# A change to a kernel

A Trainium2 kernel in raw Bass. Each change is traced through the code before it is run; then its result is given, and at the end why.

## The inputs

From the reference program:

~~~python
D_MODEL = 1024
BATCH = 1
SEQ = 256
DEPTH = 1
N_META = 16
CONV_CH = D_MODEL
CONV_WIDTH = 31
RET_HEADS = 4
RET_DK = 256
RET_DV = 512
RET_CHUNK = 128
ROPE_BASE = 10000.0
COLS_CONV = 2 * CONV_CH
COLS_Q = RET_HEADS * RET_DK
COLS_K = RET_HEADS * RET_DK
COLS_V = RET_HEADS * RET_DV
COLS_G = RET_HEADS * RET_DV
COLS_GATE = 2 * D_MODEL
PROJ_COLS = COLS_CONV + COLS_Q + COLS_K + COLS_V + COLS_G + COLS_GATE
N_EXPERTS = 32
TOP_K = 4
D_EXPERT = D_MODEL
SWIGLU_LIMIT = 7.0
SWIGLU_ALPHA = 1.702
EXPERT_BLOCK = 128
EPS = 1e-5
kernel_name = "hybrid_conv_retention_moe_block"
_drawn_inputs = setup_inputs
def setup_inputs(seed: int = 0) -> dict:
    key = jax.random.key(seed)
    ks = jax.random.split(key, 24)
    f32 = jnp.float32
    nrm = lambda k, shape, scale: jax.random.normal(k, shape, f32) * scale
    gain = lambda k, shape: 1.0 + 0.02 * jax.random.normal(k, shape, f32)
    return {
        "x": jax.random.normal(ks[0], (BATCH, SEQ, D_MODEL), f32),
        "meta_tokens": nrm(ks[1], (N_META, D_MODEL), 1.0),
        "norm_mix_w": gain(ks[2], (DEPTH, D_MODEL)),
        "w_in": nrm(ks[3], (DEPTH, D_MODEL, PROJ_COLS), D_MODEL ** -0.5),
        "conv_dw_w": nrm(ks[4], (DEPTH, CONV_WIDTH, CONV_CH), CONV_WIDTH ** -0.5),
        "conv_dw_b": nrm(ks[5], (DEPTH, CONV_CH), 0.02),
        "conv_ln_w": gain(ks[6], (DEPTH, CONV_CH)),
        "conv_ln_b": nrm(ks[7], (DEPTH, CONV_CH), 0.02),
        "w_conv_out": nrm(ks[8], (DEPTH, CONV_CH, D_MODEL), CONV_CH ** -0.5),
        "b_conv_out": nrm(ks[9], (DEPTH, D_MODEL), 0.02),
        "ret_gn_w": gain(ks[10], (DEPTH, RET_HEADS * RET_DV)),
        "w_ret_out": nrm(ks[11], (DEPTH, RET_HEADS * RET_DV, D_MODEL), (RET_HEADS * RET_DV) ** -0.5),
        "w_mix_out": nrm(ks[12], (DEPTH, D_MODEL, D_MODEL), D_MODEL ** -0.5),
        "norm_ffn_w": gain(ks[13], (DEPTH, D_MODEL)),
        "w_router": nrm(ks[14], (DEPTH, D_MODEL, N_EXPERTS), D_MODEL ** -0.5),
        "b_router": nrm(ks[15], (DEPTH, N_EXPERTS), 0.01),
        "w_gate_up": nrm(ks[16], (DEPTH, N_EXPERTS, D_MODEL, 2 * D_EXPERT), D_MODEL ** -0.5),
        "b_gate_up": nrm(ks[17], (DEPTH, N_EXPERTS, 2 * D_EXPERT), 0.02),
        "w_down": nrm(ks[18], (DEPTH, N_EXPERTS, D_EXPERT, D_MODEL), D_EXPERT ** -0.5),
        "b_down": nrm(ks[19], (DEPTH, N_EXPERTS, D_MODEL), 0.02),
        "norm_final_w": gain(ks[20], (D_MODEL,)),
    }
def setup_inputs(seed=0):
    import zlib
    import numpy as np
    out = dict(_drawn_inputs(seed))
    spreads = {}
    factors = {'b_gate_up': 5.497, 'b_down': 6.367, 'norm_final_w': 2.958}
    for name, (base, spread) in spreads.items():
        noise = np.random.default_rng([zlib.crc32(name.encode()), seed]).standard_normal(out[name].shape)
        drawn = base * np.exp(spread * noise) if base else spread * noise
        out[name] = __import__('jax').numpy.asarray(drawn.astype(out[name].dtype))
    for name, factor in factors.items():
        out[name] = (out[name] * factor).astype(out[name].dtype)
    return out
~~~

## The kernel

This version passes the check below. Parts that the changes do not touch are left out, as marked.

~~~python
from contextlib import ExitStack
import concourse.bass as bass
from concourse import mybir
F32 = mybir.dt.float32
I32 = mybir.dt.int32
U32 = mybir.dt.uint32
R32 = mybir.dt.float32r
BF16 = mybir.dt.bfloat16
ALU = mybir.AluOpType
ACT = mybir.ActivationFunctionType
AX_X = mybir.AxisListType.X
P = 128
D = 1024
KC = D // P
META = 16
REAL = 256
TT = REAL // P
TALL = META + REAL
TAPS = 31
PADL = TAPS - 1 - META
HEADS = 4
DK = 256
# ... lines 23 to 34 stand in the diff
EPS = 1e-5
LIMIT = 7.0
# ... lines 37 to 41 left out
        self.eng, self.sem, self.base, self.n = eng, sem, 0, 0
# ... lines 43 to 45 left out
    def wait(self, back=0):
# ... lines 47 to 53 left out
def build_block(nc, a, out):
    with ExitStack() as ctx:
        def sb(name, shape, dt=F32):
            return ctx.enter_context(nc.sbuf_tensor(name, shape, dt))
        def sem(name):
            return ctx.enter_context(nc.semaphore(name))
        pb = ctx.enter_context(nc.psum_tensor("pb", [P, 8, 512], F32))
        ring = sb("ring", [P, 6, KC, UNIT])
# ... lines 62 to 65 left out
        ubuf = sb("ubuf", [P, KC * (PADL + TALL)])
        scratch = sb("scratch", [P, 11268])
        whi = sb("whi", [P, HS, HW], R32)
        wlo = sb("wlo", [P, HS, HW], R32)
        bias3 = sb("bias3", [P, 3 * D], BF16)
        pick_e = sb("pick_e", [P, SLOTS], BF16)
        eid = sb("eid", [P, SLOTS])
        par = sb("par", [P, NPAR])
        ident = sb("ident", [P, P])
        ones = sb("ones", [P, P])
        before = sb("before", [P, P])
        iota_s = sb("iota_s", [P, SLOTS])
# ... lines 78 to 81 left out
        stat = sb("stat", [P, 24])
        wt = sb("wt", [P, 32, 2])
        topi = sb("topi", [P, TT, 8], U32)
        onehot = sb("onehot", [P, TT, SLOTS], BF16)
        table = sb("table", [1, MAXB + 1], I32)
        nblocks = sb("nblocks", [1, 2], I32)
# ... lines 88 to 90 left out
        upad = ubuf[:, :].rearrange("p (a b) -> p a b", a=KC)
        yret = ubuf[:, 0:KC * REAL].rearrange("p (a b) -> p a b", a=KC)
        pair_at = [0]
        def pair_of(rows, n):
            views = [parts[0:rows, pair_at[0] + c * n:pair_at[0] + (c + 1) * n] for c in range(2)]
# ... lines 96 to 107 stand in the diff
            n = 1
            for s in shape:
                n *= s
            v = flat[:, at[0]:at[0] + n]
# ... lines 112 to 137 left out
        junk1 = dflat[:, 5 * D + 384:6 * D + 384]
        sq = flat[:, 0:KC * REAL].rearrange("p (a b) -> p a b", a=KC)
        sga = rT[:, 0:KC, :]
        sgb = rT[:, KC:2 * KC, :]
        rflat = rT[:, :, :].rearrange("p a b -> p (a b)")
# ... lines 143 to 154 stand in the diff
        lg, mask, gdense, slot = (tmp(TT, NE) for _ in range(4))
        top, topf, gate4 = tmp(TT, 8), tmp(TT, TOPK), tmp(TT, TOPK)
        assert at[0] <= 4096
        xres = flat[:, 4096:4096 + TT * D].rearrange("p (a b) -> p a b", a=TT)
        x3 = flat[:, 8192:8192 + PARTS * TT * D // 2].bitcast(BF16).rearrange("p (q a b) -> p q a b", q=PARTS, a=TT)
# ... lines 160 to 167 left out
        e_in = [sem(f"e_in{s}") for s in range(6)]
# ... lines 169 to 188 left out
            sem(n) for n in ("yr_done", "sga_done", "sgb_done", "gb_done", "vm_done", "merged"))
# ... lines 190 to 223 stand in the diff
        RET = ((4, 5), (2, 5), (0, 9), (4, 6))
        GATES = ((2, 6), (0, 10), (4, 7), (2, 7))
        CONV = ((0, 11), (4, 8))
        MIX = ((2, 8), (4, 9))
# ... lines 228 to 235 stand in the diff
            def load(s, src, u):
                cols_ = slice(u * UNIT, u * UNIT + UNIT) if isinstance(u, int) else bass.ds(u * UNIT, UNIT)
                sp.dma_start(ring[:, s, :, :], src[:, :, cols_]).then_inc(landed[s], 16)
            xr = a["x"][0].rearrange("(t p) n -> p t n", p=P)
            sp.dma_start(hm[0:META, :], a["meta_tokens"]).then_inc(meta_in, 16)
            sp.dma_start(hx[:, 0, :], xr[:, 0, :]).then_inc(x_in, 16)
            sp.dma_start(wmb, a["norm_mix_w"][0:1, :].to_broadcast([P, D])).then_inc(wmb_in, 16)
            sp.dma_start(hx[:, 1, :], xr[:, 1, :]).then_inc(x_in, 16)
# ... lines 244 to 256 left out
            sp.wait_ge(m_lop, 16)
            load(1, w_in, U_G + 1)
            with sp.Fori(0, HEADS - 1) as h:
                sp.wait_ge(m_lop, 6 * h + 18)
                load(2, w_in, h + (U_Q + 1))
                sp.wait_ge(m_lop, 6 * h + 20)
                load(3, w_in, h + (U_K + 1))
                sp.wait_ge(m_lov, 6 * h + 2)
                load(4, w_in, 2 * h + (U_V + 2))
                sp.wait_ge(m_lov, 6 * h + 4)
                load(5, w_in, 2 * h + (U_V + 3))
                sp.wait_ge(m_lov, 6 * h + 6)
# ... lines 269 to 281 stand in the diff
                    load(slots + c, srcs[c], units[c])
# ... lines 283 to 292 left out
            pair(CONV[1][0], (w_co, w_co), (2, 3), 46, 44)
# ... lines 294 to 334 stand in the diff
                sp.dma_start(outr[:, t, :], osb[:, t, :]).then_inc(out_in, 16)
            sp.wait_ge(out_in, 16 * TT)
        @block.gpsimd
        def _(pool):
            pool.memset(ident[:, :], 0.0).then_inc(consts, 1)
            pool.memset(ones[:, :], 1.0).then_inc(consts, 1)
            pool.memset(before[:, :], 1.0).then_inc(consts, 1)
# ... lines 342 to 360 left out
            for t in range(3):
                rows = META if t == 2 else P
# ... lines 363 to 386 left out
            def head(h, last):
# ... lines 388 to 407 left out
                rsqrt(stat[:, 18:20], stat[:, 16:18], 2).then_inc(gp_done, 1)
# ... lines 409 to 414 left out
            rsqrt(stat[:, 18:20], stat[:, 16:18], TT).then_inc(lnp_done, 1)
            for g in range(UC):
                m_low(GATES[g][0] + 1, 1, 2 * (M_GATES + 2 * g) + 3)
            for t in range(TT):
                pool.wait_ge(vr_done, 4 + t)
# ... lines 420 to 440 stand in the diff
        @block.tensor
        def _(pe):
            def copyT(o, i, n):
                return pe.transpose(o, i, ident[0:n, 0:n])
# ... lines 445 to 580 left out
            for t in range(TT):
# ... lines 582 to 584 left out
                                    start=(k == 0), stop=(k == KC - 1))
# ... lines 586 to 595 stand in the diff
                    for n in range(PARTS * TT):
# ... lines 597 to 640 stand in the diff
            gather()
            pe.wait_ge(h2_done, 4)
            for t in range(TT):
                for c in range(2):
                    pe.matmul(pb[:, 2 * t + c, :], ident[:, :], hx[:, t, c * 512:(c + 1) * 512],
# ... lines 646 to 704 stand in the diff
            rows = {0: a["conv_dw_w"][0].rearrange("w (c p) -> (w c) p", p=P)}
            sc.dma_start(prow[:, 0, :], rows[0][0:P, :]).then_inc(par_in, 16)
            sc.dma_start(prow[0:TAPS * KC - P, 1, :], rows[0][P:TAPS * KC, :]).then_inc(par_in, 16)
# ... lines 708 to 711 left out
            for t in range(3):
# ... lines 713 to 719 left out
                sc.activation(junk1[0:rows_, :], hm[0:META, :] if t == 2 else hx[:, t, :], ACT.Square,
                              accum_out=stat[0:rows_, t:t + 1]).then_inc(sq_done, 1)
# ... lines 722 to 838 left out
            for t in range(TT):
                sc.wait_ge(xn_done, 4 + t)
                sc.activation(x3[:, 0, t, :], xn2[:, t, :], ACT.Copy).then_inc(x3_rdy, 1)
            for t in range(TT):
                sc.wait_ge(x2t, t + 1)
                sc.activation(xn2T[:, :, t * P:(t + 1) * P],
                              pb[:, 4 + 2 * t:6 + 2 * t, :].rearrange("p b (k n) -> p (b k) n", n=P),
                              ACT.Copy).then_inc(x2e, 1)
            sc.wait_ge(xr_rdy, 1)
            sc.activation(x3[:, 1, :, :], xres[:, :, :], ACT.Copy).then_inc(x3_rdy, 1)
            for t in range(TT):
                sc.wait_ge(shift_done, t + 1)
# ... lines 851 to 907 stand in the diff
                    sc.wait_ge(sq_done, 5 + t)
                sc.activation(junk2, pb[:, 2 * t:2 * t + 2, :].rearrange("p a b -> p (a b)"), ACT.Square,
                              accum_out=stat[:, t:t + 1]).then_inc(sq_done, 1)
        @block.vector
        def _(dve):
            def variance(t, rows, n):
                dve.wait_ge(sq_done, n)
                dve.tensor_scalar(stat[0:rows, 3 + t:4 + t], stat[0:rows, t:t + 1], 1.0 / D, EPS, ALU.mult,
                                  ALU.add).then_inc(vr_done, 1)
            dve.memset(bias3[3 * NE:P, :], 0.0).then_inc(zeroed, 1)
# ... lines 918 to 922 left out
            for t in range(3):
                rows = META if t == 2 else P
# ... lines 925 to 928 left out
            for t in range(3):
                dve.wait_ge(colse, t + 1)
                if t < 2:
                    src = pb[:, 4 + 2 * t:6 + 2 * t, :].rearrange("p b (k n) -> p (b k) n", n=P)
                    tok = slice(META + t * P, META + (t + 1) * P)
                else:
                    src = pb[:, 1, 0:KC * META].rearrange("p (k n) -> p k n", n=META)
# ... lines 936 to 1124 left out
            half = MAXB // 2
# ... lines 1126 to 1132 left out
            dve.memset(table[0:1, 0:1], 0).then_inc(table_done, 1)
            dve.tensor_copy(table[0:1, 1:MAXB + 1], tabf[0:1, :]).then_inc(table_done, 1)
            dve.tensor_scalar(nblocks[:, 1:2], pend[0:1, NE - 1:NE], -1.0, None, ALU.add).then_inc(table_done, 1)
            dve.tensor_copy(nblocks[:, 0:1], pend[0:1, NE - 1:NE]).then_inc(table_done, 1)
# ... lines 1137 to 1151 stand in the diff
                do(dve.tensor_scalar(gate4[:, t, :], gate4[:, t, :], stat[:, 12 + t:13 + t], None, ALU.mult))
                do(dve.tensor_tensor(hot4[:, t], hot4[:, t], gate4[:, t, :].rearrange("p (k o) -> p k o", o=1)
# ... lines 1154 to 1232 stand in the diff
                dve.wait_ge(pow_done, 6 + t)
                dve.scalar_tensor_tensor(out=osb[:, t, :], in0=pb[:, 2 * t:2 * t + 2, :].rearrange("p a b -> p (a b)"),
                                         scalar=stat[:, 6 + t:7 + t], in1=nwb[:, 1, :], op0=ALU.mult,
                                         op1=ALU.mult).then_inc(out_rdy, 1)
NAMES = ["x", "meta_tokens", "norm_mix_w", "w_in", "conv_dw_w", "conv_dw_b", "conv_ln_w", "conv_ln_b", "w_conv_out",
         "b_conv_out", "ret_gn_w", "w_ret_out", "w_mix_out", "norm_ffn_w", "w_router", "b_router", "w_gate_up",
         "b_gate_up", "w_down", "b_down", "norm_final_w"]
def shape_tables():
# ... lines 1241 to 1243 left out
    ang = (inv[:, None] * np.arange(TALL, dtype=f)[None, :]).astype(f)
    lg = np.log1p(-np.exp2(-5.0 - np.arange(HEADS)))
    n = np.arange(TALL)[None, :] - np.arange(P)[:, None]
    dec = np.where(n[:, None, :] >= 0, np.exp(lg[None, :, None] * np.maximum(n, 0)[:, None, :]), 0.0) * DK ** -0.5
# ... lines 1248 to 1253 stand in the diff
    from concourse.bass_utils import run_bass_kernel_spmd as run
# ... lines 1255 to 1261 stand in the diff
    out = nc.dram_tensor("out_0", (1, REAL, D), F32, kind="ExternalOutput").ap()
    build_block(nc, aps, out)
    return run(nc, [arrays], core_ids=[0]).results[0]["out_0"]
~~~

## The check

Each version is built for the chip and then run in the instruction-level simulator with its race detector on. The run must end, and the outputs must be finite and agree with the reference within bounds. A version can fail by a data race, a semaphore race, a deadlock, NaN or inf, wrong values, a read of memory that it has not written, or a refusal by the build. The simulator fills memory that was never written with NaN and refuses most reads of bytes that still belong to an earlier tile.

## Change 1, to the kernel above

~~~diff
--- before.py
+++ after.py
@@ -23,12 +23,12 @@
 DV = 512
 VC = DV // P
 UNIT = 256
+HID = 512
 NE = 32
 TOPK = 4
 SLOTS = 64
 MAXB = 48
-STEPS = D // UNIT
-HALVES = 6
+LOADS = 12
 HW = KC * UNIT // 2
 HS = 4
 PARTS = 3
@@ -96,12 +96,11 @@
             pair_at[0] += 2 * n
             return views
         nhi, nlo = (v.rearrange("p (k n) -> p k n", k=KC) for v in pair_of(P, KC * TALL))
-        pair_at[0] = 0
-        xhi, xlo = (v.rearrange("p (k n) -> p k n", k=KC) for v in pair_of(P, KC * SLOTS))
-        ahi, alo = (v.rearrange("p (k n) -> p k n", k=2) for v in pair_of(P, 2 * SLOTS))
-        yhi, ylo = pair_of(SLOTS, D)
-        gslot = stat[0:SLOTS, 21:22]
-        hotT = pair_of(SLOTS, REAL)[0]
+        gslot = stat[:, 21:22]
+        xT = ubuf[:, 0:512].rearrange("p (k n) -> p k n", k=KC)
+        actT = ubuf[:, 512:1024].rearrange("p (s c n) -> p s c n", s=2, c=4)
+        ysb = ubuf[:, 1024:1536]
+        hotT = ubuf[:, 1536:1536 + REAL]
         flat = scratch[:, :]
         at = [0]
         def tmp(*shape):
@@ -143,12 +142,12 @@
         lnd = flat[:, KC * REAL:(KC + 1) * REAL].rearrange("p (t n) -> p t n", t=TT)
         brows = rflat[0:3 * NE, 0:3 * D]
         gatehot = flat[:, 0:TT * SLOTS].rearrange("p (a b) -> p a b", a=TT)
-        hg = flat[0:SLOTS, 256:256 + UNIT]
-        hu = flat[0:SLOTS, 512:512 + UNIT]
-        sig = flat[0:SLOTS, 768:768 + UNIT]
-        act = flat[0:SLOTS, 1024:1024 + UNIT]
-        gates = flat[0:SLOTS, 1280:1280 + REAL]
+        hg = flat[0:SLOTS, 256:256 + HID]
+        hu = flat[0:SLOTS, 768:768 + HID]
+        sig = flat[0:SLOTS, 1280:1280 + HID]
+        gates = flat[:, 1792:1792 + REAL]
         pick = flat[:, 2048:3072]
+        act = pick[0:SLOTS, :].rearrange("p (s n) -> p s n", s=2)
         at[0] = 3072
         wr = tmp(KC, NE)
         brb, nblk, pend = tmp(NE), tmp(NE), tmp(NE)
@@ -190,34 +189,26 @@
         h2_done, x2t, x2e, lgt, route = sem("h2_done"), sem("x2t"), sem("x2e"), sem("lgt"), sem("route")
         shift_done, wt_done, route_step = sem("shift_done"), sem("wt_done"), sem("route_step")
         exp_done, rank_done, table_done = sem("exp_done"), sem("rank_done"), sem("table_done")
+        rank_step = sem("rank_step")
         w_used = sem("w_used")
-        hi_done = sem("hi_done")
-        lo_v, lo_p = sem("lo_v"), sem("lo_p")
         lgt_read = sem("lgt_read")
+        hid_done = sem("hid_done")
         min_rdy, clip_rdy, sig_rdy, prod_rdy, act_rdy = (
             sem(n) for n in ("min_rdy", "clip_rdy", "sig_rdy", "prod_rdy", "act_rdy"))
-        turned, ahi_rdy, alo_rdy = sem("turned"), sem("ahi_rdy"), sem("alo_rdy")
-        yhi_rdy, ylo_rdy, ght_done, gslot_rdy, hotT_rdy = (
-            sem(n) for n in ("yhi_rdy", "ylo_rdy", "ght_done", "gslot_rdy", "hotT_rdy"))
-        hot_rdy, gathered, xhi_rdy, xlo_rdy = sem("hot_rdy"), sem("gathered"), sem("xhi_rdy"), sem("xlo_rdy")
-        gh_rdy, sel_rdy, slot_step = sem("gh_rdy"), sem("sel_rdy"), sem("slot_step")
+        turned, at_rdy = sem("turned"), sem("at_rdy")
+        down_done, y_rdy, scat_done = sem("down_done"), sem("y_rdy"), sem("scat_done")
+        ght_done, gslot_rdy, hotT_rdy = sem("ght_done"), sem("gslot_rdy"), sem("hotT_rdy")
+        hot_rdy, gathered, xt_rdy = sem("hot_rdy"), sem("gathered"), sem("xt_rdy")
+        gh_rdy, sel_rdy, sel_used, slot_step = sem("gh_rdy"), sem("sel_rdy"), sem("sel_used"), sem("slot_step")
         zeroed, x3_rdy, xr_rdy, b3_step = sem("zeroed"), sem("x3_rdy"), sem("xr_rdy"), sem("b3_step")
         acc_done, fin, out_rdy, out_in = sem("acc_done"), sem("fin"), sem("out_rdy"), sem("out_in")
         w_in = a["w_in"][0].rearrange("(k p) n -> p k n", p=P)
         w_co = a["w_conv_out"][0].rearrange("(k p) n -> p k n", p=P)
         w_ro = a["w_ret_out"][0].rearrange("(k p) n -> p k n", p=P)
         w_mo = a["w_mix_out"][0].rearrange("(k p) n -> p k n", p=P)
-        w_gu = a["w_gate_up"][0]
-        w_dn = a["w_down"][0]
-        LAST = slice(0, HW // 2)
-        def gate_src(e, q, up):
-            c0 = (D if up else 0) + q * UNIT
-            return w_gu[bass.ds(e, 1), :, c0:c0 + UNIT].rearrange("o (k p) n -> p (o k) n", p=P)
-        def down_src(e, q):
-            return w_dn[bass.ds(e, 1), q * UNIT:(q + 1) * UNIT, :].rearrange("o (k p) n -> p (o k) n", p=P)
-        def lo_count(b, k):
-            q, h = divmod(k, HALVES)
-            return 20 * b + (5 * q + h + 1) if h < 4 else 8 * b + (2 * q + h - 3)
+        w_gu, w_dn = a["w_gate_up"], a["w_down"]
+        def expert_src(e, of, i):
+            return of[bass.ds(e, 1), i, :, :].rearrange("o p n -> p (o n)")
         UC = D // UNIT
         U_A, U_B = 0, UC
         U_Q, U_K, U_V, U_G, U_GA, U_GB = 2 * UC, 3 * UC, 4 * UC, 6 * UC, 8 * UC, 9 * UC
@@ -228,8 +219,8 @@
         M_HEADS, M_GATES = 2 * UC, 2 * UC + 6 * HEADS
         def m_raw(s, c):
             return ring[:, s, :, :].rearrange("p a b -> p (a b)")[:, c * HW:(c + 1) * HW]
-        def raw_half(k):
-            return ring[:, k // 2 % 6, :, :].rearrange("p a b -> p (a b)")[:, k % 2 * HW:(k % 2 + 1) * HW]
+        def unit_at(n):
+            return ring[:, n % 6, :, :].rearrange("p a b -> p (a b)").rearrange("p (k n) -> p k n", k=2)
         block = ctx.enter_context(nc.Block())
         @block.sync
         def _(sp):
@@ -269,13 +260,8 @@
                 load(0, w_in, 2 * h + (U_G + 2))
                 sp.wait_ge(m_lop, 6 * h + 22)
                 load(1, w_in, 2 * h + (U_G + 3))
-            def unit(e_prev, e, j):
-                q, kind = divmod(j, 3)
-                dst = ring[:, j % 6, :, :]
-                if kind == 2:
-                    dst = dst.rearrange("p a b -> p (a b)").rearrange("p (a b) -> p a b", a=2)
-                src = gate_src(e, q, kind) if kind < 2 else down_src(e if q else e_prev, q - 1 if q else STEPS - 1)
-                sp.dma_start(dst, src).then_inc(e_in[j % 6], 16)
+            def unit(n, e, of, i):
+                sp.dma_start(ring[:, n % 6, :, :].rearrange("p a b -> p (a b)"), expert_src(e, of, i)).then_inc(e_in[n % 6], 16)
             def pair(slots, srcs, units, full_a, full_b):
                 for c in range(2):
                     sp.wait_ge(a_full if c == 0 or not full_b else b_full, full_b if c and full_b else full_a)
@@ -294,41 +280,44 @@
             pair(MIX[0][0], (w_mo, w_mo), (0, 1), 48, 46)
             sp.wait_ge(a_full, 50)
             sp.wait_ge(b_full, 48)
-            unit(0, 0, 0)
-            unit(0, 0, 1)
+            unit(0, 0, w_gu, 0)
+            unit(1, 0, w_gu, 1)
             pair(MIX[1][0], (w_mo, w_mo), (2, 3), 52, 50)
             sp.dma_start(wr, a["w_router"][0].rearrange("(k p) n -> p k n", p=P)).then_inc(rout_in, 16)
             sp.dma_start(brb, a["b_router"][0:1, :].to_broadcast([P, NE])).then_inc(rout_in, 16)
             sp.dma_start(nwb[:, 0, :], a["norm_ffn_w"][0:1, :].to_broadcast([P, D])).then_inc(nwb_in, 16)
             sp.dma_start(nwb[:, 1, :], a["norm_final_w"].rearrange("(o n) -> o n", o=1)[0:1, :]
                          .to_broadcast([P, D])).then_inc(nwb_in, 16)
-            def slot_free(b, j):
-                k = 2 * (j - 6) + 1
-                if j % 3 == 2:
-                    sp.wait_ge(w_used, 24 * b + (HS + k + 1))
-                else:
-                    sp.wait_ge(lo_v, lo_count(b, k))
             sp.wait_ge(a_full, 54)
-            unit(0, 0, 2)
-            unit(0, 0, 3)
+            unit(2, 0, w_gu, 2)
+            unit(3, 0, w_gu, 3)
             sp.wait_ge(b_full, 52)
-            unit(0, 0, 4)
-            unit(0, 0, 5)
+            unit(4, 0, w_gu, 4)
+            unit(5, 0, w_gu, 5)
             sp.wait_ge(table_done, 4)
             nb = sp.value_load(nblocks[0:1, 0:1], min_val=NE, max_val=MAXB - 1)
             before_last = sp.value_load(nblocks[0:1, 1:2], min_val=NE - 1, max_val=MAXB - 2)
+            def reload(b, i, e, of, j):
+                sp.wait_ge(w_used, LOADS * b + (i - 1))
+                unit(4 + i, e, of, j)
             with sp.Fori(0, before_last) as b:
                 e0 = sp.value_load(table[0:1, bass.ds(b + 1, 1)], min_val=0, max_val=NE - 1)
                 e1 = sp.value_load(table[0:1, bass.ds(b + 2, 1)], min_val=0, max_val=NE - 1)
-                for j in range(6, 18):
-                    slot_free(b, j)
-                    unit(e0, e0 if j < 12 else e1, j % 12)
+                for i in (2, 3):
+                    reload(b, i, e0, w_gu, 4 + i)
+                for i in (4, 5):
+                    reload(b, i, e0, w_dn, i - 4)
+                for i in (6, 7, 8, 9):
+                    reload(b, i, e1, w_gu, i - 6)
+                for i in (10, 11):
+                    reload(b, i, e0, w_dn, i - 8)
+                for i in (12, 13):
+                    reload(b, i, e1, w_gu, i - 8)
             el = sp.value_load(table[0:1, bass.ds(nb, 1)], min_val=0, max_val=NE - 1)
-            for j in range(6, 12):
-                slot_free(before_last, j)
-                unit(el, el, j)
-            slot_free(before_last, 14)
-            unit(el, el, 2)
+            for i in (2, 3):
+                reload(before_last, i, el, w_gu, 4 + i)
+            for i in (4, 5, 6, 7):
+                reload(before_last, i, el, w_dn, i - 4)
             outr = out[0].rearrange("(t p) n -> p t n", p=P)
             for t in range(TT):
                 sp.wait_ge(out_rdy, t + 1)
@@ -420,21 +409,6 @@
                 rsqrt(stat[:, 6 + t:7 + t], stat[:, 3 + t:4 + t], 1).then_inc(pow_done, 1)
             pool.wait_ge(x3_rdy, TT + 1)
             pool.tensor_tensor(xres[:, :, :], xres[:, :, :], x3[:, 1, :, :], ALU.subtract).then_inc(xr_rdy, 1)
-            pool.wait_ge(table_done, 4)
-            nb = pool.value_load(nblocks[0:1, 0:1], min_val=NE, max_val=MAXB - 1)
-            def low(b, k):
-                cols_ = slice(HW // 2, HW) if k % HALVES == 5 else slice(0, HW)
-                pool.wait_ge(hi_done, 24 * b + (k + 1))
-                pool.tensor_tensor(wlo[:, k % HS, cols_], raw_half(k)[:, cols_], whi[:, k % HS, cols_].bitcast(F32),
-                                   ALU.subtract).then_inc(lo_p, 1)
-            with pool.Fori(0, nb) as b:
-                for k in range(STEPS * HALVES):
-                    if k % HALVES > 3:
-                        low(b, k)
-            for c, cols_ in enumerate((slice(0, HW), slice(HW // 2, HW))):
-                pool.wait_ge(hi_done, 24 * nb + (c + 1))
-                pool.tensor_tensor(wlo[:, c, cols_], raw_half(4 + c)[:, cols_], whi[:, c, cols_].bitcast(F32),
-                                   ALU.subtract).then_inc(lo_p, 1)
             for t in range(TT):
                 pool.wait_ge(vr_done, 6 + t)
                 rsqrt(stat[:, 6 + t:7 + t], stat[:, 3 + t:4 + t], 1).then_inc(pow_done, 1)
@@ -586,10 +560,10 @@
                 ins.then_inc(lgt, 1)
             pe.wait_ge(route, 2)
             pe.wait_ge(lgt_read, 2)
-            pe.matmul(pb[:, 6, 0:NE], before[:, :], mask[:, 0, :], start=True, stop=True).then_inc(w_used, 1)
-            pe.matmul(pb[:, 6, NE:2 * NE], before[:, :], mask[:, 1, :], start=True, stop=False).then_inc(w_used, 1)
-            pe.matmul(pb[:, 6, NE:2 * NE], ones[:, :], mask[:, 0, :], start=False, stop=True).then_inc(w_used, 1)
-            pe.matmul(pb[:, 6, 2 * NE:3 * NE], ones[:, :], mask[:, 0, :], start=True, stop=False).then_inc(w_used, 1)
+            pe.matmul(pb[:, 6, 0:NE], before[:, :], mask[:, 0, :], start=True, stop=True).then_inc(rank_step, 1)
+            pe.matmul(pb[:, 6, NE:2 * NE], before[:, :], mask[:, 1, :], start=True, stop=False).then_inc(rank_step, 1)
+            pe.matmul(pb[:, 6, NE:2 * NE], ones[:, :], mask[:, 0, :], start=False, stop=True).then_inc(rank_step, 1)
+            pe.matmul(pb[:, 6, 2 * NE:3 * NE], ones[:, :], mask[:, 0, :], start=True, stop=False).then_inc(rank_step, 1)
             pe.matmul(pb[:, 6, 2 * NE:3 * NE], ones[:, :], mask[:, 1, :], start=False, stop=True).then_inc(rank_done, 1)
             def gather():
                 for k in range(KC):
@@ -597,44 +571,61 @@
                         ins = pe.matmul(pb[:, 7, k * SLOTS:(k + 1) * SLOTS], x3[:, n % PARTS, n // PARTS, k * P:(k + 1) * P],
                                         onehot[:, n // PARTS, :], start=(n == 0), stop=(n == PARTS * TT - 1))
                 ins.then_inc(gathered, 1)
-            def split_product(pairs, stop):
-                ins = None
-                for m, (x, y) in enumerate(((0, 0), (0, 1), (1, 0))):
-                    for o, st, mv in pairs:
-                        ins = pe.matmul(o, st[x], mv[y], start=False, stop=(stop and m == 2), skip_group_check=True)
+            def loaded(n, turn):
+                pe.wait_ge(e_in[n % 6], 32 * turn + 16 * (1 + n // 6))
+            def hidden(s, n0, turn, n=None):
+                bank = 4 + s
+                if n is not None:
+                    pe.wait_ge(min_rdy, n)
+                    pe.wait_ge(clip_rdy, n)
+                for u in range(2):
+                    pe.matmul(pb[u * SLOTS:(u + 1) * SLOTS, bank, :], pick_e[:, :],
+                              bias3[:, u * D + s * HID:u * D + (s + 1) * HID],
+                              start=True, stop=False, skip_group_check=True)
+                for i in range(4):
+                    loaded(n0 + i, turn)
+                    w = unit_at(n0 + i)
+                    for k in range(2):
+                        for u in range(2):
+                            ins = pe.matmul(pb[u * SLOTS:(u + 1) * SLOTS, bank, :], xT[:, 2 * i + k, :],
+                                            w[:, k, u * HID:(u + 1) * HID], start=False,
+                                            stop=(i == 3 and k == 1), skip_group_check=True)
+                    ins.then_inc(w_used, 1)
+            def turn_act(s, n):
+                pe.wait_ge(act_rdy, n)
+                for c in range(4):
+                    ins = pe.transpose(pb[:, 7, c * SLOTS:(c + 1) * SLOTS], act[:, s, c * P:(c + 1) * P],
+                                       ident[0:SLOTS, 0:SLOTS])
+                ins.then_inc(turned, 1)
+            def down(s, n0, turn):
+                for i in range(2):
+                    loaded(n0 + i, turn)
+                    w = unit_at(n0 + i)
+                    for k in range(2):
+                        for c in range(2):
+                            ins = pe.matmul(pb[c * SLOTS:(c + 1) * SLOTS, 6, :], actT[:, s, 2 * i + k, :],
+                                            w[:, k, c * HID:(c + 1) * HID], start=False,
+                                            stop=(s == 1 and i == 1 and k == 1), skip_group_check=True)
+                    ins.then_inc(w_used, 1)
                 return ins
-            def low_ready(b, k):
-                pe.wait_ge(lo_v if k % HALVES < 4 else lo_p, lo_count(b, k))
-            def hidden(b, k, stop):
-                up = k % HALVES // 2
-                low_ready(b, k)
-                for r in range(KC // 2):
-                    c = k % 2 * (KC // 2) + r
-                    mv = [w[:, k % HS, r * UNIT:(r + 1) * UNIT] for w in (whi, wlo)]
-                    ins = split_product([(pb[0:SLOTS, 4, up * UNIT:(up + 1) * UNIT], (xhi[:, c, :], xlo[:, c, :]), mv)],
-                                        stop and r == KC // 2 - 1)
-                ins.then_inc(w_used, 1)
-            def down(k, stop):
-                st = (ahi[:, k % 2, :], alo[:, k % 2, :])
-                split_product([(pb[0:SLOTS, 5 + c, :], st, [w[:, k % HS, c * 512:(c + 1) * 512] for w in (whi, wlo)])
-                               for c in range(2)], stop).then_inc(w_used, 1)
-            def turn_act(n):
-                pe.wait_ge(act_rdy, n + 1)
+            def down_bias():
                 for c in range(2):
-                    ins = pe.matmul(pb[:, 7, c * SLOTS:(c + 1) * SLOTS], act[:, c * P:(c + 1) * P],
-                                    ident[0:SLOTS, 0:SLOTS], start=True, stop=True)
-                ins.then_inc(turned, 1)
+                    ins = pe.matmul(pb[c * SLOTS:(c + 1) * SLOTS, 6, :], pick_e[:, :],
+                                    bias3[:, 2 * D + c * HID:2 * D + (c + 1) * HID],
+                                    start=True, stop=False, skip_group_check=True)
+                ins.then_inc(sel_used, 1)
             def turn_gates():
                 for t in range(TT):
-                    ins = pe.matmul(pb[0:SLOTS, 7, t * P:(t + 1) * P], gatehot[:, t, :], ident[:, :],
-                                    start=True, stop=True)
+                    for c in range(2):
+                        ins = pe.matmul(pb[c * SLOTS:(c + 1) * SLOTS, 7, t * P:(t + 1) * P], gatehot[:, t, :], ident[:, :],
+                                        start=True, stop=True, skip_group_check=True)
                 ins.then_inc(ght_done, 1)
             def scatter(stop):
                 for t in range(TT):
-                    for n in range(4):
-                        c, part = n // 2, (yhi, ylo)[n % 2]
-                        ins = pe.matmul(pb[:, 2 * t + c, :], hotT[:, t * P:(t + 1) * P], part[:, c * 512:(c + 1) * 512],
-                                        start=False, stop=stop and n % 2 == 1, skip_group_check=True)
+                    for c in range(2):
+                        rows = slice(c * SLOTS, (c + 1) * SLOTS)
+                        ins = pe.matmul(pb[:, 2 * t + c, :], hotT[rows, t * P:(t + 1) * P], ysb[rows, :],
+                                        start=False, stop=stop, skip_group_check=True)
                 return ins
             pe.wait_ge(x3_rdy, TT + PARTS - 1)
             pe.wait_ge(hot_rdy, 2)
@@ -646,59 +637,41 @@
                               start=True, stop=False, skip_group_check=True)
             pe.wait_ge(b3_step, 6)
             pe.wait_ge(zeroed, 1)
-            pe.wait_ge(gh_rdy, 1)
-            pe.wait_ge(xlo_rdy, 1)
-            turn_gates()
             pe.wait_ge(table_done, 4)
-            nb = pe.value_load(nblocks[0:1, 0:1], min_val=NE, max_val=MAXB - 1)
-            with pe.Fori(0, nb) as b:
-                for q in range(STEPS):
-                    k = q * HALVES
-                    if q == 0:
-                        pe.wait_ge(xlo_rdy, b + 1)
-                        pe.wait_ge(sel_rdy, b + 1)
-                    pe.wait_ge(clip_rdy, 4 * b + (q + 1))
-                    pe.matmul(pb[0:SLOTS, 4, :], pick_e[:, :],
-                              bias3[:, 0:2 * D].rearrange("p (u n) -> p u n", u=2)[:, :, q * UNIT:(q + 1) * UNIT],
-                              start=True, stop=False, skip_group_check=True)
-                    hidden(b, k, False)
-                    hidden(b, k + 1, True)
-                    if q == 0:
-                        pe.wait_ge(hotT_rdy, b + 1)
-                    turn_act(4 * b + (q + 1))
-                    hidden(b, k + 2, False)
-                    hidden(b, k + 3, True)
-                    if q == 3:
-                        pe.wait_ge(hot_rdy, 2 * b + 4)
-                        pe.wait_ge(alo_rdy, 4 * b + (q + 1))
-                        gather()
-                        pe.wait_ge(hotT_rdy, b + 1)
-                        pe.wait_ge(ylo_rdy, b + 1)
-                        scatter(False)
-                    pe.wait_ge(alo_rdy, 4 * b + (q + 1))
-                    if q == 1:
-                        pe.wait_ge(ylo_rdy, b + 1)
-                        for c in range(2):
-                            pe.matmul(pb[0:SLOTS, 5 + c, :], pick_e[:, :], bias3[:, 2 * D + c * 512:2 * D + (c + 1) * 512],
-                                      start=True, stop=False, skip_group_check=True)
-                    low_ready(b, k + 4)
-                    down(k + 4, False)
-                    pe.wait_ge(lo_v, 20 * b + (5 * q + 5))
-                    low_ready(b, k + 5)
-                    down(k + 5, q == 0)
-                    if q == 3:
-                        pe.wait_ge(gh_rdy, 2 * b + 3)
-                        pe.wait_ge(xlo_rdy, b + 2)
-                        turn_gates()
-            pe.wait_ge(hotT_rdy, nb + 1)
-            turn_act(4 * nb + 1)
-            pe.wait_ge(alo_rdy, 4 * nb + 1)
-            pe.wait_ge(lo_p, 8 * nb + 1)
-            down(4, False)
-            pe.wait_ge(lo_v, 20 * nb + 1)
-            pe.wait_ge(lo_p, 8 * nb + 2)
-            down(5, True)
-            pe.wait_ge(ylo_rdy, nb + 1)
+            last = pe.value_load(nblocks[0:1, 1:2], min_val=NE - 1, max_val=MAXB - 2)
+            pe.wait_ge(xt_rdy, 1)
+            pe.wait_ge(sel_rdy, 1)
+            hidden(0, 0, 0)
+            def first_half(b, more):
+                hidden(1, 4, b, 2 * b + 1)
+                if more:
+                    pe.wait_ge(hot_rdy, 2 * b + 4)
+                    gather()
+                pe.wait_ge(hotT_rdy, b + 1)
+                pe.wait_ge(y_rdy, b + 1)
+                scatter(False).then_inc(scat_done, 1)
+                if more:
+                    pe.wait_ge(xt_rdy, b + 2)
+                turn_act(0, 2 * b + 1)
+                down_bias()
+                pe.wait_ge(at_rdy, 2 * b + 1)
+                down(0, 8, b)
+                pe.wait_ge(gh_rdy, 2 * b + 2)
+                turn_gates()
+            def second_half(b, n0):
+                pe.wait_ge(gslot_rdy, b + 1)
+                turn_act(1, 2 * b + 2)
+                pe.wait_ge(at_rdy, 2 * b + 2)
+                down(1, n0, b)
+            with pe.Fori(0, last) as b:
+                first_half(b, True)
+                pe.wait_ge(sel_rdy, b + 2)
+                hidden(0, 10, b, 2 * b + 2)
+                second_half(b, 14)
+            first_half(last, False)
+            second_half(last, 10)
+            pe.wait_ge(hotT_rdy, last + 2)
+            pe.wait_ge(y_rdy, last + 2)
             scatter(True).then_inc(acc_done, 1)
         @block.scalar
         def _(sc):
@@ -851,57 +824,38 @@
                 sc.activation(gate4[:, t, :], gate4[:, t, :], ACT.Exp, accum_out=stat[:, 10 + t:11 + t]).then_inc(exp_done, 1)
             sc.wait_ge(xr_rdy, 2)
             sc.activation(x3[:, 2, :, :], xres[:, :, :], ACT.Copy).then_inc(x3_rdy, 1)
-            def tokens(n):
-                sc.wait_ge(gathered, n)
-                sc.activation(xhi[:, :, :], pb[:, 7, :].rearrange("p (k n) -> p k n", n=SLOTS), ACT.Copy).then_inc(xhi_rdy, 1)
-            tokens(1)
             sc.wait_ge(table_done, 4)
-            nb = sc.value_load(nblocks[0:1, 0:1], min_val=NE, max_val=MAXB - 1)
-            def high(b, k):
-                if k % 2 == 0:
-                    sc.wait_ge(e_in[k // 2 % 6], 32 * b + 16 * (1 + k // 12))
-                sc.wait_ge(w_used, 24 * b + (k + 1))
-                sc.activation(whi[:, k % HS, :], raw_half(k), ACT.Copy).then_inc(hi_done, 1)
+            last = sc.value_load(nblocks[0:1, 1:2], min_val=NE - 1, max_val=MAXB - 2)
             def sigmoid(n):
-                sc.wait_ge(min_rdy, n)
+                sc.wait_ge(min_rdy, n + 1)
                 sc.activation(sig, hg, ACT.Sigmoid, scale=ALPHA).then_inc(sig_rdy, 1)
-            def act_high(n):
+            def act_turned(s, n):
                 sc.wait_ge(turned, n)
-                sc.activation(ahi[:, :, :], pb[:, 7, 0:2 * SLOTS].rearrange("p (k n) -> p k n", n=SLOTS),
-                              ACT.Copy).then_inc(ahi_rdy, 1)
-            def slot_gates(n):
-                sc.wait_ge(ght_done, n)
-                sc.activation(gates, pb[0:SLOTS, 7, 0:REAL], ACT.Copy, accum_out=gslot).then_inc(gslot_rdy, 1)
-            def out_high(b):
-                sc.wait_ge(w_used, 24 * b + (HS + 6))
-                sc.activation(yhi[:, :], pb[0:SLOTS, 5:7, :].rearrange("p a b -> p (a b)"), ACT.Copy, scale=gslot).then_inc(yhi_rdy, 1)
-            with sc.Fori(0, nb) as b:
+                sc.activation(actT[:, s, :, :], pb[:, 7, 0:4 * SLOTS].rearrange("p (c n) -> p c n", n=SLOTS),
+                              ACT.Copy).then_inc(at_rdy, 1)
+            def slot_gates(b):
+                sc.wait_ge(ght_done, b + 1)
+                sc.wait_ge(hotT_rdy, b + 1)
+                sc.activation(gates, pb[:, 7, 0:REAL], ACT.Copy, accum_out=gslot).then_inc(gslot_rdy, 1)
+            def weigh(b, used):
+                sc.wait_ge(w_used, used)
+                sc.wait_ge(scat_done, b + 1)
+                sc.wait_ge(gslot_rdy, b + 1)
+                sc.activation(ysb, pb[:, 6, :], ACT.Copy, scale=gslot).then_inc(y_rdy, 1)
+            sigmoid(1)
+            with sc.Fori(0, last) as b:
                 sc.activation(stat[:, 20:21], mhalf[:, :], ACT.Sigmoid)
-                for q in range(STEPS):
-                    k = q * HALVES
-                    high(b, k)
-                    sigmoid(4 * b + (q + 1))
-                    high(b, k + 1)
-                    if q == 0:
-                        slot_gates(b + 1)
-                    high(b, k + 2)
-                    if q == 1:
-                        out_high(b)
-                    high(b, k + 3)
-                    high(b, k + 4)
-                    act_high(4 * b + (q + 1))
-                    high(b, k + 5)
-                    if q == 3:
-                        tokens(b + 2)
-            sigmoid(4 * nb + 1)
-            slot_gates(nb + 1)
-            act_high(4 * nb + 1)
-            sc.wait_ge(e_in[2], 32 * nb + 16)
-            for k in (4, 5):
-                sc.wait_ge(w_used, 24 * nb + (k - 3))
-                sc.activation(whi[:, k % HS, :], raw_half(k), ACT.Copy).then_inc(hi_done, 1)
-            sc.wait_ge(w_used, 24 * nb + (HS + 2))
-            sc.activation(yhi[:, :], pb[0:SLOTS, 5:7, :].rearrange("p a b -> p (a b)"), ACT.Copy, scale=gslot).then_inc(yhi_rdy, 1)
+                sigmoid(2 * b + 2)
+                act_turned(0, 2 * b + 1)
+                slot_gates(b)
+                act_turned(1, 2 * b + 2)
+                sigmoid(2 * b + 3)
+                weigh(b, LOADS * b + 16)
+            sigmoid(2 * last + 2)
+            act_turned(0, 2 * last + 1)
+            slot_gates(last)
+            act_turned(1, 2 * last + 2)
+            weigh(last, LOADS * last + 12)
             sc.wait_ge(acc_done, 1)
             for t in range(TT):
                 if t:
@@ -1137,15 +1091,17 @@
             def pick_rows(b):
                 col = tabf[:, b:b + 1] if isinstance(b, int) else tabf[:, bass.ds(b, 1)]
                 dve.tensor_scalar(pick_e[:, :], eid[:, :], col, None, ALU.is_equal).then_inc(sel_rdy, 1)
-            def tokens_low(n):
-                dve.wait_ge(xhi_rdy, n)
-                dve.tensor_tensor(xlo[:, :, :], pb[:, 7, :].rearrange("p (k n) -> p k n", n=SLOTS),
-                                  xhi[:, :, :].bitcast(F32), ALU.subtract).then_inc(xlo_rdy, 1)
-            dve.memset(gatehot[:, :, :], 0.0).then_inc(gh_rdy, 1)
-            dve.memset(act, 0.0).then_inc(act_rdy, 1)
+            def tokens(n):
+                dve.wait_ge(gathered, n)
+                dve.tensor_copy(xT, pb[:, 7, :].rearrange("p (k n) -> p k n", n=SLOTS)).then_inc(xt_rdy, 1)
             dve.wait_ge(eid_in, 16)
             pick_rows(0)
-            tokens_low(1)
+            dve.wait_ge(gathered, 1)
+            dve.memset(hg, 0.0).then_inc(min_rdy, 1)
+            dve.memset(hu, 0.0).then_inc(clip_rdy, 1)
+            tokens(1)
+            dve.memset(ysb, 0.0).then_inc(y_rdy, 1)
+            dve.memset(hotT, 0.0).then_inc(hotT_rdy, 1)
             for t in range(TT):
                 dve.wait_ge(exp_done, t + 1)
                 do(dve.reciprocal(stat[:, 12 + t:13 + t], stat[:, 10 + t:11 + t]))
@@ -1154,79 +1110,50 @@
                                      .to_broadcast([P, TOPK, NE]), ALU.mult))
                 do(dve.tensor_reduce(gdense[:, t, :], hot4[:, t].rearrange("p k e -> p e k"), AX_X, ALU.add))
             dve.wait_ge(table_done, 4)
-            nb = dve.value_load(nblocks[0:1, 0:1], min_val=NE, max_val=MAXB - 1)
-            def low(b, k):
-                dve.wait_ge(hi_done, 24 * b + (k + 1))
-                dve.tensor_tensor(wlo[:, k % HS, :], raw_half(k), whi[:, k % HS, :].bitcast(F32),
-                                  ALU.subtract).then_inc(lo_v, 1)
-            def last_low(b, k):
-                dve.wait_ge(hi_done, 24 * b + (k + 1))
-                dve.tensor_tensor(wlo[:, k % HS, LAST], raw_half(k)[:, LAST], whi[:, k % HS, LAST].bitcast(F32),
-                                  ALU.subtract).then_inc(lo_v, 1)
-            def activate(n, used, half=None):
+            last = dve.value_load(nblocks[0:1, 1:2], min_val=NE - 1, max_val=MAXB - 2)
+            def gate_rows(n, e):
+                for t in range(TT):
+                    dve.tensor_scalar(gatehot[:, t, :], iota_s[:, :], slot[:, t, e:e + 1] if isinstance(e, int) else slot[:, t, bass.ds(e, 1)],
+                                      gdense[:, t, e:e + 1] if isinstance(e, int) else gdense[:, t, bass.ds(e, 1)],
+                                      ALU.is_equal, ALU.mult).then_inc(gh_rdy, 1)
+                dve.wait_ge(gh_rdy, 2 * n + 2)
+            def next_rows(n, e):
+                dve.wait_ge(hot_rdy, 2 * n)
+                dve.tensor_scalar(iota_s[:, :], iota_s[:, :], float(SLOTS), None, ALU.add).then_inc(slot_step, 1)
+                dve.wait_ge(slot_step, n)
+                for t in range(TT):
+                    dve.tensor_scalar(onehot[:, t, :], iota_s[:, :], slot[:, t, bass.ds(e, 1)], None,
+                                      ALU.is_equal).then_inc(hot_rdy, 1)
+            def activate(s, n, used):
                 dve.wait_ge(w_used, used)
-                dve.wait_ge(act_rdy, n)
-                dve.tensor_scalar(hg, pb[0:SLOTS, 4, 0:UNIT], LIMIT, None, ALU.min).then_inc(min_rdy, 1)
-                dve.tensor_scalar(hu, pb[0:SLOTS, 4, UNIT:2 * UNIT], -LIMIT, LIMIT, ALU.max, ALU.min).then_inc(clip_rdy, 1)
-                if half:
-                    low(*half)
-                    low(half[0], half[1] + 1)
+                dve.tensor_scalar(hg, pb[0:SLOTS, 4 + s, :], LIMIT, None, ALU.min).then_inc(min_rdy, 1)
+                dve.tensor_scalar(hu, pb[SLOTS:P, 4 + s, :], -LIMIT, LIMIT, ALU.max, ALU.min).then_inc(clip_rdy, 1)
                 dve.wait_ge(sig_rdy, n)
                 dve.tensor_tensor(sig, sig, hg, ALU.mult).then_inc(prod_rdy, 1)
-                dve.wait_ge(clip_rdy, n)
+                dve.wait_ge(clip_rdy, n + 1)
                 dve.wait_ge(prod_rdy, n)
-                dve.scalar_tensor_tensor(out=act, in0=hu, scalar=1.0, in1=sig, op0=ALU.add,
+                dve.scalar_tensor_tensor(out=act[:, s, :], in0=hu, scalar=1.0, in1=sig, op0=ALU.add,
                                          op1=ALU.mult).then_inc(act_rdy, 1)
-            def slots_hot(n):
-                dve.wait_ge(gslot_rdy, n)
-                dve.tensor_scalar(hotT[:, :], pb[0:SLOTS, 7, 0:REAL], 0.0, None, ALU.is_gt).then_inc(hotT_rdy, 1)
-            def act_low(n):
-                dve.wait_ge(ahi_rdy, n)
-                dve.tensor_tensor(alo[:, :, :], pb[:, 7, 0:2 * SLOTS].rearrange("p (k n) -> p k n", n=SLOTS),
-                                  ahi[:, :, :].bitcast(F32), ALU.subtract).then_inc(alo_rdy, 1)
-            def out_low(n):
-                dve.wait_ge(yhi_rdy, n)
-                dve.scalar_tensor_tensor(out=ylo[:, :], in0=pb[0:SLOTS, 5:7, :].rearrange("p a b -> p (a b)"), scalar=gslot,
-                                         in1=yhi[:, :].bitcast(F32), op0=ALU.mult, op1=ALU.subtract).then_inc(ylo_rdy, 1)
-            with dve.Fori(0, nb) as b:
-                e = dve.value_load(table[0:1, bass.ds(b + 1, 1)], min_val=0, max_val=NE - 1)
+            def slots_hot(b):
+                dve.wait_ge(gslot_rdy, b + 1)
+                dve.tensor_scalar(hotT, gates, 0.0, None, ALU.is_gt).then_inc(hotT_rdy, 1)
+            gate_rows(0, 0)
+            second = dve.value_load(table[0:1, 2:3], min_val=0, max_val=NE - 1)
+            next_rows(1, second)
+            activate(0, 1, 4)
+            with dve.Fori(0, last) as b:
                 e1 = dve.value_load(table[0:1, bass.ds(b + 2, 1)], min_val=0, max_val=NE - 1)
-                for q in range(STEPS):
-                    k = q * HALVES
-                    activate(4 * b + (q + 1), 24 * b + (HS + k - 2), (b, k))
-                    if q == 0:
-                        slots_hot(b + 1)
-                    low(b, k + 2)
-                    low(b, k + 3)
-                    if q == 1:
-                        out_low(b + 1)
-                    act_low(4 * b + (q + 1))
-                    last_low(b, k + 5)
-                    if q == 1:
-                        dve.wait_ge(ght_done, b + 1)
-                        dve.wait_ge(gh_rdy, 2 * b + 1)
-                        for t in range(TT):
-                            dve.tensor_scalar(gatehot[:, t, :], iota_s[:, :], slot[:, t, bass.ds(e, 1)],
-                                              gdense[:, t, bass.ds(e, 1)], ALU.is_equal, ALU.mult).then_inc(gh_rdy, 1)
-                        dve.wait_ge(gh_rdy, 2 * b + 3)
-                        dve.wait_ge(hot_rdy, 2 * b + 2)
-                        dve.tensor_scalar(iota_s[:, :], iota_s[:, :], float(SLOTS), None, ALU.add).then_inc(slot_step, 1)
-                        dve.wait_ge(slot_step, b + 1)
-                        dve.wait_ge(gathered, b + 1)
-                        for t in range(TT):
-                            dve.tensor_scalar(onehot[:, t, :], iota_s[:, :], slot[:, t, bass.ds(e1, 1)], None,
-                                              ALU.is_equal).then_inc(hot_rdy, 1)
-                    if q == 3:
-                        dve.wait_ge(w_used, 24 * b + (HS + 19))
-                        pick_rows(b + 1)
-                        tokens_low(b + 2)
-            activate(4 * nb + 1, 24 * nb + (HS - 2))
-            slots_hot(nb + 1)
-            act_low(4 * nb + 1)
-            dve.wait_ge(hi_done, 24 * nb + 2)
-            dve.tensor_tensor(wlo[:, 1, LAST], raw_half(5)[:, LAST], whi[:, 1, LAST].bitcast(F32),
-                              ALU.subtract).then_inc(lo_v, 1)
-            out_low(nb + 1)
+                e2 = dve.value_load(table[0:1, bass.ds(b + 3, 1)], min_val=0, max_val=NE - 1)
+                activate(1, 2 * b + 2, LOADS * b + 8)
+                tokens(b + 2)
+                dve.wait_ge(sel_used, b + 1)
+                pick_rows(b + 1)
+                slots_hot(b)
+                gate_rows(b + 1, e1)
+                next_rows(b + 2, e2)
+                activate(0, 2 * b + 3, LOADS * b + 14)
+            activate(1, 2 * last + 2, LOADS * last + 8)
+            slots_hot(last)
             for t in range(TT):
                 variance(t, P, 6 + t)
             for t in range(TT):
@@ -1248,6 +1175,10 @@
     rows = np.arange(P)
     eid = np.where(rows < 3 * NE, rows % NE, -1).astype(f)[:, None].repeat(SLOTS, 1)
     return {"eid": np.ascontiguousarray(eid), "cos": np.cos(ang).astype(f), "sin": np.sin(ang).astype(f), "decay": np.ascontiguousarray(dec.astype(f))}
+def expert_units(w_gate_up, w_down):
+    gu = w_gate_up[0].reshape(NE, 4, 2, P, 2, 2, HID).transpose(0, 5, 1, 3, 2, 4, 6).reshape(NE, 8, P, 2 * D)
+    dn = w_down[0].reshape(NE, 4, 2, P, D).transpose(0, 1, 3, 2, 4).reshape(NE, 4, P, 2 * D)
+    return {"w_gate_up": gu, "w_down": dn}
 def kernel(**inputs):
     import numpy as np
     import concourse.bacc as bacc
@@ -1255,7 +1186,8 @@
     nc = bacc.Bacc("TRN2", target_bir_lowering=False, num_devices=1)
     arrays, aps = {}, {}
     tables = shape_tables()
-    for name in NAMES + list(tables):
+    tables.update(expert_units(np.asarray(inputs["w_gate_up"]), np.asarray(inputs["w_down"])))
+    for name in dict.fromkeys(NAMES + list(tables)):
         arr = np.ascontiguousarray(tables[name] if name in tables else inputs[name])
         arrays[f"in_{name}"] = arr
         aps[name] = nc.dram_tensor(f"in_{name}", arr.shape, mybir.dt.from_np(arr.dtype), kind="ExternalInput").ap()
~~~

### Trace

1. Hunks in order.
 - Constants: `HID = 512` and `LOADS = 12` replace STEPS and HALVES.
 - Views: xT, actT, ysb, hotT move into `ubuf`. gslot and gates grow to 128 rows, and act moves into `pick`.
 - Semaphores: rank_step, hid_done, at_rdy, down_done, y_rdy, scat_done, xt_rdy and sel_used arrive; the hi/lo ones go.
 - sync: expert units are contiguous 2048-column rows, in ring slot `n % 6`.
 - gpsimd: the expert loop is removed.
 - tensor: plain fp32 products; banks 4 and 5 hidden, 6 down, 7 shared, 0-3 output.
 - scalar and vector: rewritten loops over `last`.
 - host: `expert_units` re-lays the weights.

2. Space. `ubuf` has 8 * (14 + 272) = 2288 columns; the new views end at 1536 + 256 = 1792. In scratch: gatehot 0:128, hg 256:768, hu 768:1280, sig 1280:1792, gates 1792:2048, act 2048:3072, with tmp from 3072. These do not overlap. Other uses of `pick` and the placing of hot4 and tabf are left out. No allocation grows.

3. Host layout. The gate_up columns split (u, s, 512), the rows (i, k, p). The transpose gives (e, s, i, p, k, u, 512), reshaped to 8 units of 2048. `unit_at` reads `w[:, k, u * HID:...]` against `xT[:, 2 * i + k, :]`, the same row chunk. Bias columns `u * D + s * HID` agree. Down unit j holds rows (2j+k)*128+p, and half s uses units 2s and 2s+1 with `actT[:, s, 2 * i + k, :]`. These match.

4. Do the ring counts agree? PE consumes 0-3, then per turn 4-7, 8-9, 10-13, 14-15, one w_used each, so unit n of turn b ends at 12b+n+1. `reload` with i loads unit 4+i over unit i-2, which ends at 12b+i-1, exactly the wait. Contents: n=6,7 are gate_up 6,7; 8,9 down 0,1; 10-13 next gate_up 0-3; 14,15 down 2,3; 16,17 next gate_up 4,5, which are n=4,5 of the next turn. Last turn: n=8-11 are down 0-3, and PE calls `down(1, n0, b)` with n0=10.

5. `loaded`: n=4, turn 0 waits 16; n=10 waits 32; turn 1, n=4 waits 48, the third load of slot 4. n=15 in slot 3 waits 48, after units 3 and 9. Unit n+6 is never issued before unit n is consumed, so no foreign increment meets a wait.

6. Table indices. Block b's expert is `table[b + 1]`. sync uses b+1, b+2 and finally nb. vector uses b+3 with b at most nb-2, so nb+1 at most, an index the old loop also read; the static bound is 45+3=48, inside 49. iota: gate_rows(0) at 0, next_rows(1) makes 64, turn 0's gate_rows(1) uses 64, next_rows(2) makes 128. Each pairs with the right expert.

7. Banks 4 and 5. activate n brings min_rdy and clip_rdy to n+1, the memsets giving 1. `hidden(1, 4, b, 2 * b + 1)` needs activate(1, 2b) finished, count 2b+1. `hidden(0, 10, b, 2 * b + 2)` needs activate(0, 2b+1), count 2b+2. Activation waits of 4, 12b+8 and 12b+14 equal the counts after those products. The two column halves are different quadrants, so each `start=True` clears only its own bits.

8. Bank 7 in turn b.
 - The gather follows `at_rdy` 2b of the previous turn; on turn 0 it follows xt_rdy 1.
 - turn_act(0) follows xt_rdy b+2.
 - turn_gates follows at_rdy 2b+1.
 - turn_act(1) follows gslot_rdy b+1.
 
 hotT is computed from SBUF `gates`, so vector does not touch bank 7 for it. The last turn omits the gather and its waits together.

9. Bank 6 and scatter. down_bias restarts bank 6 after y_rdy b+1, so weigh(b-1) has read it. weigh(b) waits 12b+16 in the loop and 12*last+12 at the end, both right. It overwrites ysb after scat_done b+1. hotT is rewritten after gslot_rdy b+1, which lies behind turn_gates, behind that scatter.

10. Could scatter's two row tiles collide? The Trainium skill's PSUM page says different row tiles may not write one bank at once. Rows 0:64 write banks 0 and 2, rows 64:128 banks 1 and 3: never one bank.

11. Removed wait: activate no longer waits on act_rdy. The product still reads hu and sig when the next activation begins. Scalar overwrites sig only after min_rdy of an instruction issued later on vector. Can that overtake the read? The skill's VectorE page says the next op does not start until the pipe empties; its stale-data warning concerns read-after-write. The new hazards are writes after reads, so they are ordered. The read-after-write pairs keep `prod_rdy`, `clip_rdy` and `sig_rdy`.

12. Operand reuse. act[:, 0] is rewritten after w_used 12(b-1)+14, past its transpose; act[:, 1] after 12b+8, past the previous turn_act(1). xT is rewritten after gathered b+2, issued behind hidden(1). onehot waits on the same gather. pick_e waits sel_used b+1, behind both bias products. gatehot is rewritten behind slots_hot(b). gates waits hotT_rdy b+1.

13. Cycle hunt, turn 0. vector activate(0,1) waits w_used 4 and sig 1; scalar's sigmoid(1) waits min 2, given first. PE hidden(1), gather (hot_rdy 4 from next_rows(1)), scatter on zeros, then xt_rdy 2. Vector gives that after activate(1,2), whose sigmoid(2) comes first in scalar's loop. turn_act, at_rdy, gates, gslot, then pick_rows with sel_used 1, hidden(0), activate(0,3). scalar reaches sigmoid(3) after act_turned(1,2), which needs act_rdy 2 only. The weights for w_used 12 do not wait on anything later. No cycle. The final scatter waits last+2 on both, reached.

14. Legality. hu reads partitions 64:128 and writes 0:64, one PSUM input. Transposes are fp32 in and out, [64,128] to [128,64]. fp32 products stream 512 columns, one bank. Vector's SBUF pairs all start at partition 0. The skill gives no ban on an fp32 product in the upper column tile. The new memsets of ysb and hotT follow gathered 1, after the old users of ubuf. gdense is read right after `do(...)`, whose body is left out; chained `do` calls imply it waits.

15. Numbers. Full fp32 products replace split ones, duplicated gate rows give gslot on both halves, and the zero first scatter adds nothing. The riskiest access is scalar's rewrite of sig without act_rdy, closed by `sc.wait_ge(min_rdy, n + 1)` with vector's order. No fault was followed to an end, so the forecast is a pass; the remaining doubt is unseen scratch users and the detector's view of step 11.

Verdict before the run: it passes the check (chance of passing: 80 in 100).

### Result

The version failed with a data race.

~~~text
RaceCondition: Single-core race (core 0)
WRITE(scratch) without proper synchronization with prior op READ(scratch) which is DVE instruction #480, but this WRITE is only synchronized with DVE instructions through #479.
Prior Instruction I-4831 : DVE TensorScalarPtr wait:S[prod_rdy]>=1 out=[dt.float32@scratch_set+2048:[[11268, 64], [1, 512]]] in=[dt.float32@scratch_set+768:[[11268, 64], [1, 512]], 1, dt.float32@scratch_set+1280:[[11268, 64], [1, 512]]] op0=AluOpType.add reverse0=False op1=AluOpType.mult reverse1=False apply_transpose=False is_tensor_scalar_addr=False is_scalar_tensor_tensor=True is_tensor_tensor_scan=False negate_second_output=False  update:S[act_rdy]++1
Current Instruction I-4873 : DVE TensorScalarPtr out=[dt.float32@scratch_set+768:[[11268, 64], [1, 512]]] in=[dt.float32@pb_set+264704:[[4096, 64], [1, 512]], -7, 7] op0=AluOpType.max reverse0=False op1=AluOpType.min reverse1=False apply_transpose=False is_tensor_scalar_addr=False is_scalar_tensor_tensor=False is_tensor_tensor_scan=False negate_second_output=False  update:S[clip_rdy]++1
~~~

## Trying a fix

The message names two vector instructions. The prior one, I-4831, is the product of activate(0, 1, 4): it waits prod_rdy 1, reads hu at scratch 768 and sig at 1280, and raises act_rdy. The current one, I-4873, is the clip of activate(1, 2, ...) from bank 5, writing hu. Between them no wait counts act_rdy; prod_rdy reaches only #479, the multiply. Change 1 dropped `dve.wait_ge(act_rdy, n)` together with the priming memset, and step 11 wrongly took issue order as enough. Scalar's next write of sig has no such gap, though it knows vector only through min_rdy: the min that raises it is issued after the product, so its increment covers the product too. A repair must complete each product before the hu that it reads is overwritten. Waiting for act_rdy n at the end of activate n does that; the old line would wait for a count now one too high.

~~~diff
--- before.py
+++ after.py
@@ -1135,4 +1135,5 @@
                 dve.scalar_tensor_tensor(out=act[:, s, :], in0=hu, scalar=1.0, in1=sig, op0=ALU.add,
                                          op1=ALU.mult).then_inc(act_rdy, 1)
+                dve.wait_ge(act_rdy, n)
             def slots_hot(b):
                 dve.wait_ge(gslot_rdy, b + 1)
~~~

Activation n raises act_rdy to n, so the new wait asks for an increment already issued by vector and cannot close a cycle. The next hg write, and through its min_rdy the next sigmoid, then follow the product's reads of hu and sig. No space or other count changes. Recounts of the ring, banks 4 to 7, gates, hotT and ysb agree. The remaining risk is a fault in later turns or left-out lines that this race hid. Chance of passing: 86 in 100.

The patched version passed the check.

The run confirms that the missing completion order was this fault and that no fault hidden behind it fails the check; the patched version was not run on a chip. The wait is real order, so it cures. It gives up the product's overlap with `tokens(b + 2)`, which a wait for `act_rdy` n - 1 at the start of activate n would keep. That wait must stand before the clip that writes `hu`. "knows vector only through min_rdy" holds for `sigmoid(2 * b + 2)`; `sigmoid(2 * b + 3)` also follows `act_turned(1, 2 * b + 2)`.

## Why change 1 failed

The race detector's rule, shown by its message, is that an overwrite needs synchronization with the earlier read, even between two vector instructions. Before the change the memset of `act` made the count 1, so `dve.wait_ge(act_rdy, n)` meant product n-1. Harm on a chip is unlikely: the skill calls the Vector queue strict FIFO, and the 512-column write of `hg` stands between. The stale reads that its VectorE page measures are read-after-write, so this is inferred.

The trace in hindsight. Step 11 found the place and closed it wrongly: "The new hazards are writes after reads, so they are ordered." It assumed that an engine's in-order start satisfies the check. It also left out what the VectorE page says right after, that the gap is not a data-visibility fence and that an op which is not held starts earlier.

The printed code gave the warning: the removed wait came with `dve.memset(act, 0.0).then_inc(act_rdy, 1)`, so it was a same-engine wait with its own priming increment. Tracing `w_used` 8 back through `hidden(1, ...)` shows no `act_rdy`. The last step named this doubt, but it ranked scalar's rewrite of `sig` as the riskiest access and did not name vector's own rewrite of `hu`.

Step 13 is loose too: `act_turned(1, 2)` needs `turned` 2, hence also `gslot_rdy` 1, not `act_rdy` 2 only. The cycle verdict stands. The counts in steps 4 to 7 hold on recount.

To carry over. When a rewrite drops a same-engine completion wait on vector, list the buffers that the instruction waited for reads or writes, and find, for each later overwrite of them and each later read of what it wrote, another semaphore path from its completion or an explicit drain. Between vector instructions, queue order alone does not satisfy this race detector, even for write-after-read.
